# A change to a kernel

A Trainium2 kernel in raw Bass. Each change is traced through the code before it is run; then its result is given, and at the end why.

## The inputs

From the reference program:

~~~python
D_MODEL = 2048
BATCH = 1
SEQ = 256
DEPTH = 1
CHUNK = 64
Q_BLOCK = 128
ROPE_THETA = 500000.0
EPS = 1e-6
NEG_INF = -1e30
N_BRANCHES = 2
MLA_HEADS = 8
MLA_NOPE = 128
MLA_ROPE = 64
MLA_V = 128
MLA_Q_RANK = 512
MLA_KV_RANK = 256
DSA_HEADS = 8
DSA_KV_HEADS = 2
DSA_GROUP = DSA_HEADS // DSA_KV_HEADS
DSA_HEAD_DIM = 128
DSA_ROT = DSA_HEAD_DIM // 4
IDX_HEADS = 16
IDX_DIM = 64
IDX_ROT = IDX_DIM // 4
DSA_TOPK_MAX = 256
PEER_HEADS = 8
PEER_N_KEYS = 128
PEER_N_EXPERTS = PEER_N_KEYS * PEER_N_KEYS
PEER_KEY_DIM = 128
PEER_TOPK = 16
PEER_TOKEN_BLOCK = 128
IN_SIZES = (
    MLA_Q_RANK,
    MLA_KV_RANK,
    MLA_ROPE,
    DSA_HEADS * DSA_HEAD_DIM,
    DSA_KV_HEADS * DSA_HEAD_DIM,
    DSA_KV_HEADS * DSA_HEAD_DIM,
    IDX_HEADS * IDX_DIM,
    IDX_DIM,
    IDX_HEADS,
    N_BRANCHES * D_MODEL,
)
IN_WIDTH = sum(IN_SIZES)
D_MIX = D_MODEL
MLSTM_WIDTH = D_MIX // 2
MLSTM_HEADS = 4
MLSTM_HEAD_DIM = MLSTM_WIDTH // MLSTM_HEADS
MLSTM_CHUNK = 128
CONV_WIDTH = 4
def setup_inputs(seed=0):
    out = dict(first_inputs(seed))
    for name, value in second_inputs(seed + 1).items():
        if name != "x":
            out[name + "_2"] = value
    return out
def setup_inputs(seed=0):
    import zlib
    import numpy as np
    out = dict(_drawn_inputs(seed))
    spreads = {}
    factors = {}
    for name, (base, spread) in spreads.items():
        noise = np.random.default_rng([zlib.crc32(name.encode()), seed]).standard_normal(out[name].shape)
        drawn = base * np.exp(spread * noise) if base else spread * noise
        out[name] = __import__('jax').numpy.asarray(drawn.astype(out[name].dtype))
    for name, factor in factors.items():
        out[name] = (out[name] * factor).astype(out[name].dtype)
    return out
~~~

## The kernel

This version passes the check below. Parts that the changes do not touch are left out, as marked.

~~~python
import math
from contextlib import ExitStack
import numpy as np
import concourse.bass as bass
from concourse import mybir
F32 = mybir.dt.float32
F32R = mybir.dt.float32r
I32 = mybir.dt.int32
U32 = mybir.dt.uint32
ALU = mybir.AluOpType
ACT = mybir.ActivationFunctionType
AX = mybir.AxisListType
P = 128
T = 256
QT = T // P
D = 2048
KT = D // P
# ... lines 18 to 25 left out
MLA_HEADS, MLA_NOPE, MLA_ROPE, MLA_V, Q_RANK, KV_RANK = 8, 128, 64, 128, 512, 256
DSA_HEADS, DSA_KV, HEAD = 8, 2, 128
IDX_HEADS, IDX_DIM = 16, 64
# ... lines 29 to 35 left out
STAGES = [("proj1", 28), ("gates1", 32), ("branch1", 16), ("out1", 16), ("wq1", 8), ("u1", 128), ("v1", 128),
          ("z2", 41), ("out2a", 8), ("out2b", 8), ("wq2", 16), ("u2", 128), ("v2", 128)]
def tile_bases():
    base, evac, b, e = {}, {}, 0, 0
    for name, n in STAGES:
        base[name], evac[name] = b, e
        b += n
        e += 0 if name[0] == "v" else n
    return base, evac
# ... lines 45 to 72 left out
def build_two_blocks(nc, a):
    base, evac = tile_bases()
    nstage = dict(STAGES)
    with ExitStack() as ctx:
# ... lines 77 to 102 left out
        (c_n1, c_mlstm, c_n2, c_fin2, c_bias, c_half_pi, c_pair, c_eight, c_d) = (
# ... lines 104 to 150 left out
        gates, merged, x1 = [rows(76, 92), rows(0, 16)], rows(0, 16), rows(32, 48)
        merged_hl = over_work("merged_hl", 96, [P, KT, 2 * T], F32R)
        x_hl = over_work("x_hl", 0, [P, KT, 2 * T], F32R)
# ... lines 154 to 212 left out
        x_hi, x_split = sem("x_hi"), sem("x_split")
# ... lines 214 to 219 left out
        tile_out = sem("tile_out")
# ... lines 221 to 283 left out
        def tiles(eng, first, last, body):
            turns = (last - first) // 2
            if turns > 0:
                with eng.Fori(0, turns) as turn:
                    body(turn * 2 + first, 0)
                    body(turn * 2 + (first + 1), 1)
# ... lines 290 to 293 left out
        def stops_of(between, hot, n):
            inner = set(between) | {n}
            if hot:
                inner |= {hot[0], hot[0] + 2, hot[0] + GROUPS}
            return sorted(inner)
        def group_of(hot, first, i):
            if hot and hot[0] <= first < hot[0] + GROUPS:
                return i - hot[0], first - hot[0] >= 2
            return None, False
        def experts(pe, blk, split_of, gemm):
# ... lines 304 to 306 left out
            gemm(f"wq{blk}", acts=[(x_split, 16 * (blk - 1) + 4 * c + 4) for c in range(4)], src=x_hl, first_done=total_square)
            pe.wait_ge(tile_out, evac[f"u{blk}"])
# ... lines 309 to 330 left out
            def hot(g, half, wait):
# ... lines 332 to 338 left out
            gemm(f"u{blk}", between={SLOTS_TILE: turn_slots}, hot=(HOT_PE, hot), acts=split_of({1: 3, 2: 6}[blk]))
            pe.wait_ge(tile_out, evac[f"u{blk}"] + 128)
            pe.wait_ge(parts_out, GROUPS * blk)
            b = base[f"v{blk}"]
# ... lines 343 to 348 left out
                        c_h, c_l = (act_hl[:, par, lo + t * P:lo + t * P + P] for lo in (0, T))
                        pe.matmul(ps, c_h, w_hi[:, c, :], start=first, stop=False, skip_group_check=True)
                        pe.matmul(ps, c_h, w_lo[:, c, :], start=False, stop=False, skip_group_check=True)
                        mm = pe.matmul(ps, c_l, w_hi[:, c, :], start=False, stop=False, skip_group_check=True)
                    mm.then_inc(quarter_used, 1)
            out_tile(0, 0, True)
            tiles(pe, 1, 128, lambda i, u: out_tile(i, (1 + u) % 2, False))
            for c in range(4):
                pe.wait_ge(ffn_out, 8 * (blk - 1) + 2 * c + 2)
                for kk in range(4):
                    for t in range(QT):
                        mm = pe.transpose(psum[:, 2 * c + kk // 2, (kk % 2) * T + t * P:(kk % 2) * T + t * P + P],
                                          ffn[:, t, c * 512 + kk * P:c * 512 + kk * P + P], ident)
                mm.then_inc(ffn_turned, 1)
        def act_experts(act, blk, root, begin, stage, plain, split):
            if blk == 1:
                act.wait_ge(keys_clear, 1)
                act.dma_start(peer_keys1[0:64, :, 0:P], a["keys1"][0:64]).then_inc(keys_loaded, 16)
                act.dma_start(peer_keys1[64:P, :, P:T], a["keys1"][64:P]).then_inc(keys_loaded, 16)
# ... lines 368 to 374 stand in the diff
                for h in range(PEER_HEADS):
                    act.wait_ge(scores_done, u + 1)
                    act.copy(key_scores[t][:, 2 * h:2 * h + 2, :], psum[:, 2 + u % 2, 0:T].rearrange("p (q n) -> p q n", q=2)).then_inc(scores_out, 1)
                    u += 1
            act.wait_ge(x_kept, {1: 16, 2: 48}[blk])
            def exponentials():
                act.wait_ge(gate_exp_in, QT * blk)
                act.activation(ch_e, ch_e, ACT.Exp).then_inc(gate_exp, 1)
            def keep_slots():
                for t in range(QT):
                    act.wait_ge(slots_done, QT * (blk - 1) + t + 1)
                    act.copy(slots[:, :, t * P:t * P + P], psum[:, 4 + t, 0:3 * P].rearrange("p (j s) -> p j s", j=3)).then_inc(slots_ready, 1)
            def gelu(i, par):
                act.wait_ge(quarter_used, (i + base[f"u{blk}"]) * 4 + 4)
                turn = i - (par if blk == 1 else 1 - par)
                if blk == 2 or not isinstance(i, int) or i >= 2:
                    act.wait_ge(acts_stored[par], turn * 8 + 1024 * (blk - 1))
                act.activation(acts_out[:, par, :], psum[:, par, 0:T], ACT.Gelu).then_inc(tile_out, 1)
            h0 = GROUPS * (blk - 1)
# ... lines 394 to 399 left out
            stage(f"u{blk}", gelu, between={EXP_TILE: exponentials, SLOTS_TILE: keep_slots}, hot=(HOT_ACT, gather), begun=True)
            b = base[f"v{blk}"]
            act.wait_ge(quarter_used, 4 * b)
            act.wait_ge(tile_out, evac[f"u{blk}"] + 128)
# ... lines 404 to 418 left out
            if blk == 1:
                z0 = base["z2"]
# ... lines 421 to 428 left out
            if blk == 1:
                act.wait_ge(gains_made, 1)
                for c in range(4):
                    act.wait_ge(x2_ready, c + 1)
                    for k in range(4 * c, 4 * c + 4):
                        act.activation(act_hl[:, k, 0:T], x_t[:, k, :], ACT.Copy, scale=c_turn[:, k:k + 1]).then_inc(x2_hi, 1)
# ... lines 435 to 442 left out
        def dve_experts(dve, blk, link, root_of, low, stage):
            n_wq, gain = nstage[f"wq{blk}"], {1: c_ffn, 2: c_n2}[blk]
            def query_out(i, par):
                dve.wait_ge(quarter_used, (i + base[f"wq{blk}"]) * 4 + 4)
                dve.tensor_tensor(peer_q[:, i, :], psum[:, par, 0:T], stat[:, 2, :], ALU.mult).then_inc(tile_out, 1)
            def normalise_for_experts():
                root_of(3 * blk, D)
                dve.wait_ge(quarter_used, 4 * base[f"wq{blk}"])
                yield
                for c in range(4):
                    some = slice(4 * c, 4 * c + 4)
                    h = normed[c % 2]
                    for kk in range(4):
                        k = 4 * c + kk
                        ins = dve.scalar_tensor_tensor(h[:, kk, :], x1[:, k, :], gain[:, k:k + 1], stat[:, 2, :], ALU.mult, ALU.mult)
# ... lines 458 to 461 left out
                    dve.tensor_tensor(act_hl[:, some, T:2 * T], h, act_hl[:, some, 0:T].bitcast(F32), ALU.subtract).then_inc(act_ready, 1)
# ... lines 463 to 469 left out
            stage(f"wq{blk}", query_step, steps_between=range(n_wq - 1), upcoming=f"u{blk}")
# ... lines 471 to 500 left out
            def choose():
                for t in range(QT):
# ... lines 503 to 510 left out
                    dve.tensor_tensor(ch_e[:, t], ch_v, ch_v[:, :, 0:1].broadcast_to([P, PEER_HEADS, PEER_K]), ALU.subtract).then_inc(gate_exp_in, 1)
# ... lines 512 to 529 left out
            def hot(g, half, wait):
                if isinstance(g, int) and g == 0:
                    dve.wait_ge(slots_ready, 2 * blk)
                    link(dve.tensor_copy(gate_parts[:, 0, :].bitcast(F32R), slots[:, 0, :]))
                    link(dve.tensor_tensor(gate_parts[:, 1, :], slots[:, 0, :], gate_parts[:, 0, :], ALU.subtract))
# ... lines 535 to 545 left out
            stage(f"u{blk}", steps_between=choose(), between={SLOTS_TILE: finish_choice}, hot=(HOT_DVE, hot))
            b = base[f"v{blk}"]
            def lows(i, u):
                dve.wait_ge(c_hi, i + (128 * (blk - 1) + 1))
                dve.tensor_tensor(act_hl[:, u, T:2 * T], gate_e[:, i, :], act_hl[:, u, 0:T].bitcast(F32), ALU.subtract).then_inc(c_lo, 1)
                low(i + b, (b + u) % 2)
# ... lines 552 to 564 left out
            if blk == 1:
                z0 = base["z2"]
                low(z0, z0 % 2, (0, 1, 2))
# ... lines 568 to 572 left out
            def lows_of_block(c):
                dve.wait_ge(x2_ready, c + 1)
                for k in range(4 * c, 4 * c + 4):
                    dve.wait_ge(x2_hi, k + 1)
                    ins = dve.scalar_tensor_tensor(act_hl[:, k, T:2 * T], x_t[:, k, :], c_turn[:, k:k + 1],
                                                   act_hl[:, k, 0:T].bitcast(F32), ALU.mult, ALU.subtract)
                ins.then_inc(act_ready, 1)
            add_experts(0)
            for c in range(4):
                if c < 3:
                    add_experts(c + 1)
                if blk == 1:
                    if c == 2:
                        low(z0, z0 % 2, (3,))
# ... lines 587 to 690 left out
        def values_out(act, some, banks):
            for m in some:
                act.wait_ge(vt_done, m + 2 - m % 2)
                at = (m % 2) * T
                for c in range(QT):
                    ins = act.activation(v_one[:, c, m // 2, (m % 2) * P:(m % 2) * P + P], psum[:, banks[(m - some[0]) // 2], at + c * P:at + c * P + P],
                                         ACT.Copy, scale=token_root[:, c:c + 1])
# ... lines 698 to 702 left out
        def act_mlstm(act):
            def sums_out(some, banks):
                for u, bank in zip(some, banks):
                    act.wait_ge(num_done, u + 1)
                    act.copy(nums[:, u, :], psum[:, bank, 0:257]).then_inc(num_out, 1)
            def squares(some):
                for u in some:
                    act.activation(glu_gate[:, u, :], nums[:, u, 0:256], ACT.Square, accum_out=ssq[:, u:u + 1]).then_inc(sq_known, 1)
            for step in range(1, 8):
                if step == 2:
                    states_out(act, range(4, 8))
                if step == 3:
                    for c in range(QT):
                        act.wait_ge(pmt_done, c + 1)
                        act.copy(pt_m[:, 4 * c:4 * c + 4, :], psum[:, 4 + c, :].rearrange("p (h n) -> p h n", n=P)).then_inc(pmt_ready, 1)
                if step == 4:
                    sums_out(range(6), (2, 3, 6, 7, 4, 5))
                if step == 5:
# ... lines 721 to 732 stand in the diff
                    ins.then_inc(hm_ready, 1)
                yield
        def act_mix(act):
            for k in range(8):
                act.wait_ge(mix_ready, k + 1)
                act.copy(act_hl[:, k, 0:T], mix[:, k, :]).then_inc(mix_hi, 1)
        def dve_gates(dve, link, step):
            if step == 11:
                dve.wait_ge(tile_out, evac["z2"] + 9)
                link(dve.tensor_tensor(z_g[:, 0, :], z_g[:, 0, :], stat[:, 2, :], ALU.mult))
                dve.tensor_scalar(z_g[:, 0, :], z_g[:, 0, :], c_bias, None, ALU.add).then_inc(gate_bias, 1)
            if step == 13:
                dve.wait_ge(gt_done, 1)
                dve.tensor_copy(g_row, psum[:, 2, 0:T].rearrange("p (c n) -> p c n", c=QT)[:, :, 0:8]).then_inc(gate_read, 1)
                dve.wait_ge(gate_read, 1)
                dve.scalar_tensor_tensor(as_ch(soft), g_f, -1.0, g_f, ALU.mult, ALU.max).then_inc(ml_in, 1)
            if step == 15:
                dve.wait_ge(ml_out, 1)
                dve.tensor_scalar(soft, soft, 1.0, None, ALU.add).then_inc(ml_in, 1)
            if step == 17:
                dve.wait_ge(ml_out, 2)
                dve.scalar_tensor_tensor(as_ch(lf), g_f, 0.0, as_ch(soft), ALU.min, ALU.subtract).then_inc(lf_ready, 1)
            if step == 21:
# ... lines 756 to 758 left out
                link(dve.tensor_tensor(as_ch(b_v), g_li, as_ch(cum), ALU.subtract))
# ... lines 760 to 769 left out
            if step == 26:
# ... lines 771 to 777 left out
                dve.tensor_tensor(e_in[:, 0:8], m_int, m_t, ALU.subtract)
                dve.tensor_scalar(e_in[:, 8:16], m_t, -1.0, None, ALU.mult)
                dve.tensor_tensor(e_in[:, 16:20], b_v[:, 0:4], b_max, ALU.subtract)
                dve.tensor_tensor(e_in[:, 20:24], m_loc, m_new, ALU.subtract).then_inc(ml_in, 1)
# ... lines 782 to 791 left out
                                            None, ALU.mult)
                ins.then_inc(kw_ready, 1)
        def dve_mlstm(dve, link):
            for step in range(1, 8):
                if step == 2:
                    dve.wait_ge(decay_ready, 1)
                    for c in range(QT):
                        dve.wait_ge(qk_done, c + 1)
                        dve.scalar_tensor_tensor(p_m[:, 4 * c:4 * c + 4, :], psum[:, 2 + c, :].rearrange("p (h n) -> p h n", n=P), MLSTM_DIM ** -0.5,
                                                 decay[:, 4 * c:4 * c + 4, :], ALU.mult, ALU.mult).then_inc(pm_ready, 1)
                if step == 5:
                    for h in range(4):
                        dve.wait_ge(inter_done, h + 1)
                        dve.wait_ge(num_out, 5 + h)
                        dve.scalar_tensor_tensor(nums[:, 4 + h, :], psum[:, 4 + h, 0:257], s_int[:, 4 + h:5 + h], nums[:, 4 + h, :],
                                                 ALU.mult, ALU.add).then_inc(inter_out, 1)
                    dve.wait_ge(inter_out, 4)
                    total_den = nums[:, :, 256]
                    link(dve.scalar_tensor_tensor(den, total_den, -1.0, total_den, ALU.mult, ALU.max))
# ... lines 811 to 821 stand in the diff
                yield
        def dve_mix(dve):
            dve.wait_ge(o_gate_ready, 1)
            for k in range(8):
# ... lines 826 to 832 stand in the diff
                    ins.then_inc(act_ready, 1)
        def pe_s5_inputs(pe):
            for part in range(2):
                pe.wait_ge(blk_ready, part + 1)
                for half in range(2):
                    for j in range(4):
                        k = 4 * half + j
                        mm = pe.transpose(psum[:, 3 + 2 * part + half, j * P:j * P + P], b_blk[part][:, k * P:k * P + P], ident)
                    mm.then_inc(bt_done, 1)
        def block_squares(pe, c):
            pe.wait_ge(x2_square, c + 1)
            pe.wait_ge(weights_made, 16)
            for k in range(4 * c, 4 * c + 4):
                mm = pe.matmul(psum[:, SQ_BANK[4], 0:T], square_w[:, k, :], tmp[:, k, :], start=k == 0, stop=k == 15)
            if c == 3:
                mm.then_inc(sum_ready, 1)
        def pe_s5(pe):
            def drive(j):
                if j == 0:
# ... lines 852 to 858 left out
                pe.wait_ge(tile_out, evac["z2"] + j + 1)
# ... lines 860 to 940 left out
        def act_s5_steps(act):
            def sines(j):
# ... lines 943 to 948 left out
                act.activation(made[:, 0:4, :], near_t, ACT.Sin, scale=-two_pi)
                act.activation(made[:, 4:8, :], turn_t, ACT.Sin, scale=-two_pi, bias=c_half_pi).then_inc(table_ready, 1)
# ... lines 951 to 957 left out
        def act_weights(act, n):
            act.wait_ge(gains_made, 1)
            act.wait_ge(table_ready, 8)
            for k in (2 * n, 2 * n + 1):
                act.activation(square_w[:, k, :], ones, ACT.Copy, scale=c_square[:, k:k + 1]).then_inc(weights_made, 1)
# ... lines 963 to 981 left out
        def last_tap(act, k):
# ... lines 983 to 986 left out
            act.wait_ge(tile_out, evac["z2"] + 10 + k)
            act.activation(qk[:, k, :], z_qk[:, k, :], ACT.Copy, scale=c_conv[:, k, 3:4]).then_inc(tap_out, 1)
        def act_s5(act, root):
# ... lines 990 to 997 left out
            for step in range(1, 41):
                if step == 2:
                    act_s5_inputs(act)
                if step in (3, 4):
                    for j in range(4 * (step - 3), 4 * (step - 3) + 4):
                        act.activation(through[:, j, :], ident, ACT.Copy, scale=c_d[:, j:j + 1]).then_inc(through_made, 1)
# ... lines 1004 to 1011 left out
                if step == 8:
                    root(5)
                if step == 14:
                    act.wait_ge(ml_in, 1)
                    act.activation(soft, soft, ACT.Exp, scale=-1.0).then_inc(ml_out, 1)
# ... lines 1017 to 1052 left out
        def dve_s5_tables(dve, link):
# ... lines 1054 to 1069 left out
            dve.tensor_scalar(ar1, ar1, 1.0, None, ALU.subtract)
# ... lines 1071 to 1075 left out
            for out, x, y, op in ((fr, ar1, ai, ALU.add), (fi, ai, ar1, ALU.subtract)):
# ... lines 1077 to 1083 left out
            for j in range(8):
# ... lines 1085 to 1093 left out
                link(dve.scalar_tensor_tensor(near_t, near_t, magic, turn_t, ALU.subtract, ALU.subtract))
# ... lines 1095 to 1101 left out
        def dve_s5_inputs(dve, link):
# ... lines 1103 to 1106 left out
            for out, x, y, op in ((b_bar[0], b_raw[0], b_raw[1], ALU.subtract), (b_bar[1], b_raw[1], b_raw[0], ALU.add)):
# ... lines 1108 to 1129 left out
        def dve_s5(dve, link, mean_of):
# ... lines 1131 to 1148 left out
            def add_and_scan(j):
                dve.wait_ge(xs_used, j + 1)
                dve.tensor_tensor(turned[:, :, 0, :], turned[:, :, 0, :], crossed[:, :, 1, :], ALU.add)
                link(dve.tensor_tensor(turned[:, :, 1, :], turned[:, :, 1, :], crossed[:, :, 0, :], ALU.subtract))
# ... lines 1153 to 1161 left out
            def convolve(k):
                dve.wait_ge(tile_out, evac["z2"] + 10 + k)
# ... lines 1164 to 1216 left out
        def low_outputs(dve, half):
# ... lines 1218 to 1220 left out
            dve.tensor_tensor(ys_lo[:, some], z_u[:, some], ys_hi[:, some].bitcast(F32), ALU.subtract).then_inc(ys_split, 1)
        @block.sync
        def _(sp):
            def x_arrives(c):
                sp.dma_start(x_t[:, 4 * c:4 * c + 4], a["x"][:, 4 * c:4 * c + 4]).then_inc(x_loaded[c], 16)
            def acts_leave(blk, i, par):
                sp.wait_ge(tile_out, i + (evac[f"u{blk}"] + 1))
# ... lines 1228 to 1232 left out
            def stream(stage, w, between={}, beside=None, apart=0):
                b = base[stage]
# ... lines 1235 to 1255 left out
                for stop in sorted(between) + [nstage[stage]]:
                    tiles(sp, first, stop, lambda i, u: both(i, u, first))
                    if stop in between:
                        between[stop]()
                    first = stop
            def stream_experts(blk):
                def store(i, u, first):
                    if first >= STORE_LAG:
                        acts_leave(blk, i - STORE_LAG, (base[f"u{blk}"] + first + u - STORE_LAG) % 2)
                def fetch(i, u, first):
                    if first < STORE_LAG:
                        last = 128 - STORE_LAG + first
                        acts_leave(blk, last, (base[f"u{blk}"] + last) % 2)
                    if first == 0:
                        for j in range(2):
                            par = (base[f"u{blk}"] + j) % 2
# ... lines 1272 to 1279 left out
                stream(f"v{blk}", a[f"v{blk}"], between={64: lambda: residual_back(blk), 127: lambda: None}, beside=fetch, apart=STORE_LAG + 1)
# ... lines 1281 to 1286 left out
            def x_for_block1():
                sp.wait_ge(o_ready, 16)
                sp.dma_start(x1, a["x"]).then_inc(x_again, 16)
            def keep_x(blk):
                sp.wait_ge(tile_out, evac[f"wq{blk}"])
                sp.dma_start(x_mid, x1).then_inc(x_kept, 16)
            stream("branch1", a["w_branch1"], between={2: x_for_block1})
            stream("out1", a["w_out1"])
            stream("wq1", a["w_q1"], between={2: lambda: keep_x(1)})
# ... lines 1296 to 1310 left out
            def x_top():
# ... lines 1312 to 1314 left out
                sp.dma_start(x1[:, 8:16], x_mid[:, 8:16]).then_inc(x_again, 16)
            def x_rest():
                sp.wait_ge(ys_split, 2)
                sp.dma_start(x1[:, 0:8], x_mid[:, 0:8]).then_inc(x_again, 16)
            stream("z2", a["w_z2"], between={2: first_tables, **{4 * j: lambda j=j: table_back(j) for j in range(2, 8)}, 40: x_top})
            stream("out2a", a["w_out2a"], between={2: x_rest})
            stream("out2b", a["w_out2b"])
            stream("wq2", a["w_q2"], between={2: lambda: keep_x(2)})
# ... lines 1323 to 1328 left out
        def _(pe):
# ... lines 1330 to 1339 left out
            def gemm(stage, halves=1, steps_between=(), between={}, acts=(), hot=None, src=act_hl, first_done=None, chunk_done=None, half_rows=False):
                b, e = base[stage], evac[stage]
                hi, lo = src if isinstance(src, tuple) else (src[:, :, 0:T], src[:, :, T:2 * T])
                def one(i, par, wait, chunks=()):
                    if wait:
                        pe.wait_ge(tile_out, i + (e - 1))
# ... lines 1346 to 1361 left out
                for _ in steps_between:
# ... lines 1363 to 1369 left out
                def tile_and_group(i, u, first):
                    one(i, bank_of(b, first, u), True)
                    g, wait = group_of(hot, first, i)
                    if g is not None:
                        hot[1](g, (first - hot[0] + u) % 2, wait)
                for stop in stops_of(between, hot, nstage[stage]):
                    tiles(pe, first, stop, lambda i, u: tile_and_group(i, u, first))
                    if stop in between:
                        between[stop]()
# ... lines 1379 to 1389 left out
            gemm("proj1", between={9: total_of_start}, acts=split_of(1))
            pe.wait_ge(tile_out, evac["gates1"])
# ... lines 1392 to 1495 left out
            gemm("gates1", steps_between=attend())
# ... lines 1497 to 1499 left out
            gemm("z2", steps_between=pe_s5(pe), acts=split_of(4), chunk_done=lambda c: block_squares(pe, c))
            gemm("out2a", halves=2, half_rows=True, steps_between=pe_mlstm(pe), acts=[(ys_split, 1), (ys_split, 2), (ys_split, 2), (ys_split, 2)], src=(ys_hi, ys_lo))
            gemm("out2b", halves=2, half_rows=True, acts=[(act_ready, 18), (act_ready, 20), (act_ready, 20), (act_ready, 20)])
# ... lines 1503 to 1509 left out
        def _(act):
# ... lines 1511 to 1513 left out
            def root(n):
                act.wait_ge(mean_ready, n + 1)
                act.activation(stat[:, 1, :], stat[:, 0, :], ACT.Sqrt).then_inc(root_ready, 1)
# ... lines 1517 to 1524 left out
            def begin(name):
                split(base[name], base[name] % 2, base[name] > 0)
            def stage(name, leave=None, steps_between=(), between={}, begun=False, hot=None, lead=None, upcoming=None):
                b, n = base[name], nstage[name]
                if not begun:
                    begin(name)
                if lead:
                    lead(0)
                def body(i, u, first=0):
                    par = bank_of(b, first, u)
                    if lead:
                        lead(i)
                    split(i + b, par, True)
                    if leave:
                        leave(i - 1, 1 - par)
                    g, wait = group_of(hot, first, i)
                    if g is not None:
                        hot[1](g, (first - hot[0] + u) % 2, wait)
                first = 1
                for _ in steps_between:
                    body(first, first)
                    first += 1
                for stop in stops_of(between, hot, n):
                    tiles(act, first, stop, lambda i, u: body(i, u, first))
                    if stop in between:
                        between[stop]()
                    first = stop
                if upcoming:
                    begin(upcoming)
                if leave:
                    leave(n - 1, (b + n - 1) % 2)
            def plain(name, dst):
                b = base[name]
                def leave(i, par):
                    act.wait_ge(quarter_used, (i + b) * 4 + 4)
                    act.copy(dst[:, i, :], psum[:, par, 0:T]).then_inc(tile_out, 1)
                return leave
            act.wait_ge(cols_loaded, 16)
            for c in range(4):
                act.wait_ge(x_loaded[c], 16)
                for k in range(4 * c, 4 * c + 4):
                    act.activation(act_hl[:, k, 0:T], x_t[:, k, :], ACT.Copy, scale=c_mix[:, k:k + 1]).then_inc(start_hi, 1)
# ... lines 1567 to 1581 left out
            stage("proj1", plain("proj1", proj), between={10: lambda: root(0), 11: more_loads, 20: rope_sines}, begun=True)
            root(1)
            root(2)
# ... lines 1585 to 1600 left out
            def relus(batch):
# ... lines 1602 to 1606 left out
                act.activation(relu[:, 0:512 * n], psum[:, lo:lo + n, :].rearrange("p b n -> p (b n)"), ACT.Relu,
                               scale=IDX_DIM ** -0.5).then_inc(relu_done, 1)
# ... lines 1609 to 1634 left out
            def gate_leave(i, par):
                act.wait_ge(quarter_used, (i + base["gates1"]) * 4 + 4)
                act.copy(gates[i // 16][:, i % 16, :], psum[:, par, 0:T]).then_inc(tile_out, 1)
            stage("gates1", gate_leave, steps_between=attend(), upcoming="branch1")
            act.wait_ge(tile_out, evac["branch1"])
            def open_gates(i):
                act.wait_ge(proj_scaled, i + (N_PROJ1 + 17))
                for g in gates:
                    ins = act.activation(g[:, i, :], g[:, i, :], ACT.Sigmoid)
                ins.then_inc(gates_ready, 1)
            stage("branch1", begun=True, lead=open_gates)
            stage("out1")
            act_experts(act, 1, root, begin, stage, plain, split)
            act.dma_start(flat(127, 128), a["tri"]).then_inc(masks_loaded, 16)
            act.dma_start(glu_raw, a["glu"]).then_inc(glu_loaded, 16)
            z_plain = plain("z2", z)
            def z_leave(i, par):
                if i == 0:
                    root(4)
                if i == 8 or 25 <= i < 33:
                    if i in (8, 25):
                        act.wait_ge(tile_out, evac["z2"] + i)
                    z_plain(i, par)
            stage("z2", z_leave, steps_between=act_s5(act, root), begun=True, upcoming="out2a")
            smooth(act, 7)
# ... lines 1660 to 1668 stand in the diff
        def _(pool):
            pool.wait_ge(act_ready, 4)
            for k in range(16):
                to = start_sq if k else start_total
                pool.tensor_tensor(to[:, 0, :], x_t[:, k, :], x_t[:, k, :], ALU.mult).then_inc(start_tile, 1)
                if k:
                    pool.wait_ge(start_tile, 2 * k)
                    pool.tensor_tensor(start_total[:, 0, :], start_total[:, 0, :], start_sq[:, 0, :], ALU.add).then_inc(start_tile, 1)
                    pool.wait_ge(start_tile, 2 * k + 1)
            pool.wait_ge(root_known, 1)
            for m in range(N_PROJ1):
                pool.wait_ge(tile_out, m + 1)
                pool.tensor_tensor(proj[:, m, :], proj[:, m, :], start_root, ALU.mult).then_inc(proj_scaled, 1)
            for i in range(32):
                pool.wait_ge(tile_out, evac["gates1"] + i + 1)
                g = gates[i // 16][:, i % 16, :]
                pool.tensor_tensor(g, g, start_root, ALU.mult).then_inc(proj_scaled, 1)
            for blk in range(2):
                for k in range(16):
                    pool.wait_ge(tile_out, evac["out1"] + k + 1 if blk == 0 else evac["out2b"] + k // 2 + 1)
                    to = sq_one if k else sq_total
                    pool.tensor_tensor(to[:, 0, :], x1[:, k, :], x1[:, k, :], ALU.mult).then_inc(sq_tile, 1)
# ... lines 1691 to 1706 left out
        def _(dve):
# ... lines 1708 to 1723 left out
                mean_of(n, dim, EPS)
                dve.wait_ge(root_ready, n + 1)
                link(dve.reciprocal(stat[:, 2, :], stat[:, 1, :]))
            def scaled(dst):
                return dve.tensor_tensor(dst, dst, stat[:, 2, :].unsqueeze(1).broadcast_to([P, dst.shape[1], T]), ALU.mult)
            def split_act(src, used, norm=False, begun=None):
                if used:
                    dve.wait_ge(quarter_used, used)
                for c in range(4):
                    some = slice(4 * c, 4 * c + 4)
                    if norm:
                        link(scaled(src[:, some]))
                    link(dve.tensor_copy(act_hl[:, some, 0:T], src[:, some]))
                    dve.tensor_tensor(act_hl[:, some, T:2 * T], src[:, some], act_hl[:, some, 0:T].bitcast(F32), ALU.subtract).then_inc(act_ready, 1)
                    if begun and c == 0:
                        low(base[begun], base[begun] % 2)
            def low(T0, par, quarters=(0, 1, 2, 3)):
                for c in quarters:
# ... lines 1742 to 1748 stand in the diff
                def body(i, u, first=0):
                    par = bank_of(b, first, u)
                    low(i + b, par)
                    if leave:
                        leave(i - 1, 1 - par)
                    g, wait = group_of(hot, first, i)
                    if g is not None:
                        hot[1](g, (first - hot[0] + u) % 2, wait)
                first = 1
                for _ in steps_between:
                    body(first, first)
                    first += 1
                for stop in stops_of(between, hot, n):
                    assert first <= stop
                    if hot and first == hot[0]:
                        body(first, 0, first)
                        body(first + 1, 1, first)
                    else:
                        tiles(dve, first, stop, lambda i, u: body(i, u, first))
# ... lines 1768 to 1773 stand in the diff
                    leave(n - 1, (b + n - 1) % 2)
            dve.wait_ge(cols_loaded, 16)
            for c in range(4):
                dve.wait_ge(x_loaded[c], 16)
                for k in range(4 * c, 4 * c + 4):
                    dve.wait_ge(start_hi, k + 1)
                    ins = dve.scalar_tensor_tensor(act_hl[:, k, T:2 * T], x_t[:, k, :], c_mix[:, k:k + 1],
                                                   act_hl[:, k, 0:T].bitcast(F32), ALU.mult, ALU.subtract)
                ins.then_inc(act_ready, 1)
                dve.wait_ge(hi_ready, c + 1)
                dve.tensor_tensor(w_lo[:, c, :], raw[:, c // 2, (c % 2) * 512:(c % 2) * 512 + 512],
                                  w_hi[:, c, :].bitcast(F32), ALU.subtract).then_inc(lo_ready, 1)
            def angles():
                dve.wait_ge(pos_loaded, 16)
                link(dve.tensor_copy(pos_f[:, 0, :], pos_i[:, 0, :].bitcast(I32)))
                for kind in range(3):
                    ins = dve.tensor_scalar(rope_s[:, kind, :], pos_f[:, 0, :], c_freq[:, kind:kind + 1], None, ALU.mult)
                link(ins)
# ... lines 1792 to 1799 left out
            stage("proj1", between={10: root_of_start, 12: angles, 14: lambda: reduce_angle(dve, link, rope_s, turns), 17: fold})
# ... lines 1801 to 1851 left out
            def shift(p):
# ... lines 1853 to 1856 left out
                scale = ((MLA_NOPE + MLA_ROPE) if br == 0 else HEAD) ** -0.5
                for t in range(QT):
                    at, nk = P * t, P * (t + 1)
                    ins = dve.scalar_tensor_tensor(s_sb[:, p % 3, at:at + nk], psum[:, 2 + p % 2, at:at + nk], scale,
# ... lines 1861 to 1889 left out
            stage("gates1", steps_between=attend(), begun=False)
            dve.wait_ge(o_ready, 16)
            split_act(o_heads, 4 * base["branch1"], begun="branch1")
            def merge(i, par):
                dve.wait_ge(quarter_used, (i + base["branch1"]) * 4 + 4)
# ... lines 1895 to 1900 left out
                ins.then_inc(tile_out, 1)
                dve.wait_ge(tile_out, i + (evac["branch1"] + 1))
# ... lines 1903 to 1906 left out
                dve.tensor_tensor(merged_hl[:, i, T:2 * T], merged[:, i, :], merged_hl[:, i, 0:T].bitcast(F32),
                                  ALU.subtract).then_inc(merged_split, 1)
            stage("branch1", merge, upcoming="out1")
            dve.memset(peer_keys1, 0.0).then_inc(keys_clear, 1)
            def residual(blk, gain):
                name, done = f"out{blk}", 16 * (blk - 1)
                def leave(i, par):
                    dve.wait_ge(quarter_used, (i + base[name]) * 4 + 4)
                    dve.tensor_tensor(x1[:, i, :], psum[:, par, 0:T], x1[:, i, :], ALU.add).then_inc(tile_out, 1)
                    dve.wait_ge(tile_out, i + (evac[name] + 1))
                    g = gain[:, bass.ds(i, 1)]
                    dve.tensor_scalar(x_hl[:, i, 0:T], x1[:, i, :], g, None, ALU.mult).then_inc(x_hi, 1)
                    dve.wait_ge(x_hi, i + (done + 1))
                    dve.scalar_tensor_tensor(x_hl[:, i, T:2 * T], x1[:, i, :], g, x_hl[:, i, 0:T].bitcast(F32), ALU.mult,
                                             ALU.subtract).then_inc(x_split, 1)
                return leave
            dve.wait_ge(x_again, 16)
            stage("out1", residual(1, c_ffn), upcoming="wq1")
            dve_experts(dve, 1, link, root_of, low, stage)
            def z_leave(i, par):
                if i == 0:
                    mean_of(4, D, EPS * EPS)
                    dve.wait_ge(root_ready, 5)
                    dve.reciprocal(stat[:, 2, :], stat[:, 1, :]).then_inc(block_root, 1)
                    dve.wait_ge(block_root, 1)
                if i == 8 or 25 <= i < 33:
                    return
                if i == 40:
                    low_outputs(dve, 1)
                dve.wait_ge(quarter_used, (i + base["z2"]) * 4 + 4)
                if i in (9, 33):
                    dve.wait_ge(tile_out, evac["z2"] + i)
                dve.tensor_tensor(z[:, i, :], psum[:, par, 0:T], stat[:, 2, :], ALU.mult).then_inc(tile_out, 1)
            stage("z2", z_leave, steps_between=dve_s5(dve, link, mean_of), upcoming="out2a")
            def first_half(i, par):
# ... lines 1942 to 1970 stand in the diff
            for c in range(4):
                scaled(xb[:, 4 * c:4 * c + 4]).then_inc(block_in, 1)
TWO_PI = [6.28125, 0.0019340515136718750, 1.2556659146e-6]
def reduce_angle(dve, link, angle, turns):
    magic = 12582912.0
    link(dve.tensor_scalar(turns, angle, 1 / (2 * math.pi), magic, ALU.mult, ALU.add))
    link(dve.tensor_scalar(turns, turns, magic, None, ALU.subtract))
    for part in TWO_PI:
        link(dve.scalar_tensor_tensor(angle, turns, -part, angle, ALU.mult, ALU.add))
    link(dve.tensor_scalar(angle, angle, 3.1415925, -3.1415925, ALU.min, ALU.max))
def weight_tiles(w):
    m = w.shape[1] // P
    return np.ascontiguousarray(w.reshape(2, 8, P, m, P).transpose(3, 0, 2, 1, 4).reshape(m, 2, P, 1024))
def by_rows(w, k):
    return np.ascontiguousarray(w.reshape(k, P, -1).transpose(1, 0, 2))
def lay_out(i):
    x = {k: np.asarray(v) for k, v in i.items()}
    col = lambda v: v.reshape(-1, P).T
    mats, freq, mask = rope_and_masks()
    w = x["w_in"][0]
    cut = lambda lo, hi: w[:, lo:hi]
# ... lines 1992 to 2051 left out
~~~

## The check

Each version is built for the chip and then run in the instruction-level simulator with its race detector on. The run must end, and the outputs must be finite and agree with the reference within bounds. A version can fail by a data race, a semaphore race, a deadlock, NaN or inf, wrong values, a read of memory that it has not written, or a refusal by the build. The simulator fills memory that was never written with NaN and refuses most reads of bytes that still belong to an earlier tile.

## Change 1, to the kernel above

~~~diff
--- before.py
+++ after.py
@@ -368,7 +368,7 @@
             else:
                 act.wait_ge(act_ready, 20)
                 act.dma_start(peer_keys2, a["keys2"]).then_inc(keys_loaded, 16)
-            stage(f"wq{blk}", between={2: lambda: root(3 * blk)})
+            stage(f"wq{blk}", between={2: lambda: root(3 * blk)}, begun=blk == 2)
             begin(f"u{blk}")
             u = 16 * (blk - 1)
             for t in range(QT):
@@ -721,12 +721,12 @@
                     sums_out((6, 7), (2, 3))
                     act.wait_ge(num_out, 4)
                     squares(range(4))
-                if step == 6:
                     act.wait_ge(inter_out, 4)
                     squares(range(4, 8))
-                if step == 7:
+                if step == 6:
                     act.wait_ge(ml_in, 4)
                     act.activation(rt, ms, ACT.Sqrt).then_inc(ml_out, 1)
+                if step == 7:
                     act.wait_ge(scale_known, 1)
                     for u in range(8):
                         ins = act.activation(nums[:, u, 0:256], nums[:, u, 0:256], ACT.Copy, scale=token_scale[:, u:u + 1])
@@ -811,11 +811,10 @@
                     link(dve.tensor_tensor(den, den, e_out[:, 8:16], ALU.max))
                     link(dve.reciprocal(r_den, den))
                     link(dve.tensor_tensor(den_sq, r_den, r_den, ALU.mult))
-                if step == 6:
                     dve.wait_ge(sq_known, 8)
                     link(dve.tensor_tensor(ms, ssq, den_sq, ALU.mult))
                     dve.tensor_scalar(ms, ms, 1.0 / MLSTM_DIM, EPS, ALU.mult, ALU.add).then_inc(ml_in, 1)
-                if step == 7:
+                if step == 6:
                     dve.wait_ge(ml_out, 4)
                     link(dve.reciprocal(token_scale, rt))
                     dve.tensor_tensor(token_scale, token_scale, r_den, ALU.mult).then_inc(scale_known, 1)
@@ -826,7 +825,8 @@
                 dve.wait_ge(hmt_done, k // 2 + 1)
                 dve.scalar_tensor_tensor(mix[:, k, :], psum[:, 2 + k // 2, (k % 2) * T:(k % 2) * T + T], c_mlstm[:, k:k + 1], z_o[:, k, :],
                                          ALU.mult, ALU.mult).then_inc(mix_ready, 1)
-            for k in range(8):
+        def dve_mix_lows(dve, some):
+            for k in some:
                 dve.wait_ge(mix_hi, k + 1)
                 ins = dve.tensor_tensor(act_hl[:, k, T:2 * T], mix[:, k, :], act_hl[:, k, 0:T].bitcast(F32), ALU.subtract)
                 if k % 2:
@@ -1660,9 +1660,13 @@
             states_out(act, range(4))
             act.wait_ge(tile_out, evac["out2a"])
             act.activation(z_o, z_o, ACT.Sigmoid).then_inc(o_gate_ready, 1)
-            stage("out2a", steps_between=act_mlstm(act), begun=True, upcoming="out2b")
+            stage("out2a", steps_between=act_mlstm(act), begun=True)
             act_mix(act)
-            stage("out2b", begun=True)
+            def high_out(i, par):
+                act.wait_ge(tile_out, i + (evac["out2b"] + 1))
+                for k in (2 * i, 2 * i + 1):
+                    act.activation(x_hl[:, k, 0:T], x1[:, k, :], ACT.Copy, scale=c_n2[:, k:k + 1]).then_inc(x_hi, 1)
+            stage("out2b", high_out, steps_between=range(7), upcoming="wq2")
             act_experts(act, 2, root, begin, stage, plain, split)
             root(7)
         @block.gpsimd
@@ -1742,7 +1746,7 @@
                     dve.wait_ge(hi_ready, T0 * 4 + (c + 1))
                     dve.tensor_tensor(w_lo[:, c, :], raw[:, 2 * par + c // 2, (c % 2) * 512:(c % 2) * 512 + 512],
                                       w_hi[:, c, :].bitcast(F32), ALU.subtract).then_inc(lo_ready, 1)
-            def stage(name, leave=None, steps_between=(), between={}, begun=True, hot=None, upcoming=None):
+            def stage(name, leave=None, steps_between=(), between={}, begun=True, hot=None, upcoming=None, turn=None):
                 b, n = base[name], nstage[name]
                 if not begun:
                     low(b, b % 2)
@@ -1768,6 +1772,8 @@
                     if stop in between:
                         between[stop]()
                     first = stop
+                if turn:
+                    turn()
                 if upcoming:
                     low(base[upcoming], base[upcoming] % 2)
                 if leave:
@@ -1942,29 +1948,38 @@
                 m = (2 * i + 8) % 16
                 dve.wait_ge(x_again, 48 if i < 4 else 64)
                 dve.wait_ge(output_root_known, 1)
-                if i == 7:
-                    dve_mix(dve)
                 for k in (m, m + 1):
                     dve.scalar_tensor_tensor(x1[:, k, :], x1[:, k, :], c_fin[:, k:k + 1], output_root, ALU.mult, ALU.mult).then_inc(x1_scaled, 1)
                 dve.wait_ge(x1_scaled, 2 * i + 2)
                 dve.wait_ge(quarter_used, (i + base["out2a"]) * 4 + 4)
                 two = x1[:, m:m + 2].rearrange("p k t -> p (k t)")
                 dve.tensor_tensor(two, psum[:, par, :], two, ALU.add).then_inc(tile_out, 1)
+                if i == 6:
+                    dve_mix(dve)
+            def turn_to_memory():
+                b = base["out2b"]
+                dve_mix_lows(dve, range(4))
+                low(b, b % 2, (0,))
+                dve_mix_lows(dve, range(4, 8))
+                low(b, b % 2, (1, 2, 3))
+            def low_out(i):
+                for k in (2 * i, 2 * i + 1):
+                    g = c_n2[:, k:k + 1]
+                    dve.wait_ge(x_hi, 16 + k + 1)
+                    dve.scalar_tensor_tensor(x_hl[:, k, T:2 * T], x1[:, k, :], g, x_hl[:, k, 0:T].bitcast(F32), ALU.mult, ALU.subtract).then_inc(x_split, 1)
             def second_half(i, par):
                 dve.wait_ge(quarter_used, (i + base["out2b"]) * 4 + 4)
                 two = x1[:, 2 * i:2 * i + 2].rearrange("p k t -> p (k t)")
                 if i == 0:
                     dve.wait_ge(tile_out, evac["out2b"])
                 dve.tensor_tensor(two, psum[:, par, :], two, ALU.add).then_inc(tile_out, 1)
-                dve.wait_ge(tile_out, i + (evac["out2b"] + 1))
-                for k in (2 * i, 2 * i + 1):
-                    g = c_n2[:, k:k + 1]
-                    dve.tensor_scalar(x_hl[:, k, 0:T], x1[:, k, :], g, None, ALU.mult).then_inc(x_hi, 1)
-                for k in (2 * i, 2 * i + 1):
-                    g = c_n2[:, k:k + 1]
-                    dve.wait_ge(x_hi, 16 + k + 1)
-                    dve.scalar_tensor_tensor(x_hl[:, k, T:2 * T], x1[:, k, :], g, x_hl[:, k, 0:T].bitcast(F32), ALU.mult, ALU.subtract).then_inc(x_split, 1)
-            stage("out2a", first_half, steps_between=dve_mlstm(dve, link), upcoming="out2b")
+                if i:
+                    dve.wait_ge(tile_out, i + evac["out2b"])
+                    low_out(i - 1)
+                if i == 7:
+                    dve.wait_ge(tile_out, i + (evac["out2b"] + 1))
+                    low_out(i)
+            stage("out2a", first_half, steps_between=dve_mlstm(dve, link), turn=turn_to_memory)
             stage("out2b", second_half, steps_between=range(7), upcoming="wq2")
             dve_experts(dve, 2, link, root_of, low, stage)
             root_of(7, D)
~~~

### Trace

1. The hunks in order.
- `act_experts`: stage `wq{blk}` gets `begun=blk == 2`.
- `act_mlstm`: `squares(range(4, 8))` with its `inter_out` wait moves to step 5, and the square root to step 6 (`inter_out`, `sq_known`, `ml_in`, `ml_out`).
- `dve_mlstm`: the `ms` work moves to step 5, `token_scale` to step 6.
- `dve_mix`: its second loop becomes `dve_mix_lows(dve, some)` (`mix_hi`, `act_ready`, `act_hl`).
- ACT tail: out2a loses `upcoming`; out2b begins itself, gains `high_out` (writes `x_hl` highs, increments `x_hi`) and `upcoming="wq2"`.
- DVE `stage`: a `turn` hook before `upcoming`.
- DVE out2 stages: `dve_mix` moves from the head of `first_half(7)` to the tail of `first_half(6)`; `turn_to_memory`, `low_out` and a new `second_half`.

2. Is every weight tile split exactly once? On ACT, out2a ends without `begin("out2b")`. After `act_mix`, `stage("out2b", ...)` has `begun=False` and calls `begin(name)`. Then `steps_between=range(7)` runs body(1) to body(7), `first` becomes 8, and the only stop is 8, so `tiles(act, 8, 8, ...)` has `turns` 0. Next `begin("wq2")` runs, then `high_out(7, ...)`. Block 2's wq stage is entered with `begun` true, block 1's still begins itself. On DVE, out2b tile 0 gets quarter 0 and then quarters 1 to 3 in `turn_to_memory`; `stage("out2b", second_half, ...)` keeps the default `begun=True`. Each tile is handled once, in quarter order.

3. Can mLSTM step 5 lock up? A step's code runs before body of that number. ACT step 5: `sums_out((6, 7), (2, 3))` brings `num_out` to 8, squares 0 to 3, then `act.wait_ge(inter_out, 4)`. DVE step 5 waits `inter_done` h+1 and `num_out` 5+h, up to 8, which ACT has given before it blocks, and raises `inter_out` to 4. ACT then squares 4 to 7, `sq_known` reaches 8, and DVE passes `dve.wait_ge(sq_known, 8)`. Does PE need ACT's tile 5 split before `inter_done`? PE's lines are omitted, but in the passing version DVE already waited for `inter_done` before its own `low` of tile 5. PE could not finish tile 5 without that, so the products do not sit behind it.

4. Steps 6 and 7. `ml_in` is 3 after the gates (steps 13, 15, 26) and 4 at DVE step 5. ACT step 6 waits 4 and raises `ml_out` to 4. DVE step 6 waits 4 and raises `scale_known`. ACT step 7 waits 1 and scales `nums`. No wait points to a later step of the other engine. The in-place scaling touches columns 0:256, and DVE's denominator read used column 256; `ssq` was complete before `ms`.

5. The moved `dve_mix`. In body(7) DVE does `low` of tile 7, then `first_half(6, ...)`, whose `i == 6` branch calls it. It waits `hmt_done` up to 4. ACT issues `hm_ready` in step 7, with `scale_known` already given. If PE transposes before tile 7, nothing is missing. If after, tile 7 needs `low` of tile 7 (done), ACT's split of tile 7 (after step 7, no DVE wait among the printed ones), and `tile_out` at `i + (e - 1)`, e+6, while seven tiles are already added. It proceeds either way.

6. What order was lost by the move? Formerly `low(out2b tile 0)` came first, and its `hi_ready` implied that PE had used out2a tile 7. Now `mix` may be written while PE still reads `ys_hi` and `ys_lo` for tile 7, unless the transposes come later. This matters only if `mix` shares bytes with those. The allocation lines are left out, so no overlap can be shown. `act_hl`, which `act_mix` writes, is not the source of out2a: `src=(ys_hi, ys_lo)`. The ys tiles are filled during z2 while PE reads `act_hl`, so they cannot be the same bytes.

7. `turn_to_memory`: DVE has already made all eight `mix_ready`. ACT runs `act_mix`, eight `mix_hi`, without waiting on DVE's lows, then splits out2b tile 0. DVE lows 0 to 3 raise `act_ready` by two to 18, quarter 0 follows, lows 4 to 7 make 20, then the other quarters. PE waits `(act_ready, 18), (act_ready, 20), ...`. These agree.

8. `first_half(7)` now follows. Does PE overwrite its bank? The base of out2a is 28+32+16+16+8+128+128+41 = 397, so tile 7 sits in bank 404 % 2 = 0; out2b starts at 405, bank 1. PE tile 0 waits `tile_out` at e-1, which is out2a's tile 6 added, and tile 6 used bank 1. The banks differ. PE tile 1 in bank 0 waits for `evac["out2b"]`, which includes tile 7.

9. out2b by hand. ACT body(1): split tile 1, then `high_out(0)` waits evac+1. DVE body(1): `low` tile 1 (its `hi_ready` is already issued), `second_half(0)` adds tile 0 and increments; no `low_out`. ACT writes highs 0 and 1, `x_hi` 18. Body(2): DVE adds tile 1, waits evac+1, then `low_out(0)` waits 17 and 18. Body(5): DVE adds tile 4, `low_out(3)` waits up to 24, given by ACT's `high_out(3)` in its body(4). End: ACT runs `begin("wq2")` before `high_out(7)`, so DVE's `low` for wq2 gets its `hi_ready`; PE tile 7 needs `tile_out` evac+6, given in DVE body(6). DVE adds tile 7, increments, does `low_out(6)` (30), waits evac+8, then `low_out(7)` (32). No cycle.

10. Are the new accesses ordered? ACT reads `x1[:, k, :]` after the `tile_out` of the very add that wrote it. DVE's `low_out(i - 1)` waits both that `tile_out` and `x_hi`. The Trainium skill's VectorE page warns that a same-engine read after write needs a semaphore; here the waits remain, shifted by one tile, with i = 7 closing itself. PE reads `x_hl` after `x_split` 16+4c+4, raised by DVE after it saw ACT's `x_hi`.

11. Is `x_hi` mixed? Its first 16 increments are DVE's, each waited on by DVE in out1; the next 16 are ACT's alone. Earlier users of the work rows under `x_hl`: DVE wrote the highs at the same point formerly; ACT now starts behind the same DVE increments, after every out2a tile. PE's older reads are behind `quarter_used`.

12. Legality: `ACT.Copy` with a `[P, 1]` pointer scale into an F32R slice has the form used for `act_hl`, and the Trainium skill's ScalarE page allows per-partition scale operands. `c_n2` is a loaded column, and ACT has waited `cols_loaded`. The lows subtract the rounded highs, so the split stays exact.

13. Keys: `act.wait_ge(act_ready, 20)` and the `peer_keys2` load now come after out2b on ACT. That is later than before, and `act_ready` 20 is reached by then without the load. `root(6)` waits for sums that depend on DVE's `tile_out`, not on ACT.

14. Forecast: the counts, banks and orders close. The riskiest new access is ACT's write of `x_hl` highs from `x1`, closed by `act.wait_ge(tile_out, i + (evac["out2b"] + 1))` and, towards DVE, `dve.wait_ge(x_hi, 16 + k + 1)`. A possible overlap of `mix` with the ys tiles remains unseen. A pass is expected.

Verdict before the run: it passes the check (chance of passing: 80 in 100).

### Result

The version passed the check. It also gave the right result on a Trainium2 chip.

## Why change 1 passed

A near version deadlocked:

~~~text
DeadlockException: Deadlock detected!
simulate(): machine quiescent with 38 timeline(s) still parked — deadlock:
  core 0 I-1187: parked on SemWait { wait: SyncWait { sync_type: semaphore, id: 129, ant_name: Some("tile_out"), wait_mode: sem_ge_imm, wait_value: Some(285), wait_reg: None }, receive_overhead_ns: 0 }
  core 0 I-14421: parked on SemWait { wait: SyncWait { sync_type: semaphore, id: 129, ant_name: Some("tile_out"), wait_mode: sem_ge_imm, wait_value: Some(285), wait_reg: None }, receive_overhead_ns: 8 }
[cut]
~~~

From that version to this one:

~~~diff
--- before.py
+++ after.py
@@ -369,5 +369,5 @@
                 act.wait_ge(act_ready, 20)
                 act.dma_start(peer_keys2, a["keys2"]).then_inc(keys_loaded, 16)
-            stage(f"wq{blk}", between={2: lambda: root(3 * blk)})
+            stage(f"wq{blk}", between={2: lambda: root(3 * blk)}, begun=blk == 2)
             begin(f"u{blk}")
             u = 16 * (blk - 1)
@@ -1667,5 +1667,5 @@
                 for k in (2 * i, 2 * i + 1):
                     act.activation(x_hl[:, k, 0:T], x1[:, k, :], ACT.Copy, scale=c_n2[:, k:k + 1]).then_inc(x_hi, 1)
-            stage("out2b", high_out, steps_between=range(7))
+            stage("out2b", high_out, steps_between=range(7), upcoming="wq2")
             act_experts(act, 2, root, begin, stage, plain, split)
             root(7)
~~~

The easiest place to break was the end of `out2b`. On DVE `stage`, `low(base[upcoming], ...)` stands before `leave(n - 1, ...)`: DVE waits for `hi_ready` of the first `wq2` tile before `second_half(7)` adds the last `out2b` tile. `high_out(7)` on ACT waits for that addition, `tile_out` at 7 + 277 + 1 = 285. So ACT must issue the first `wq2` split before `high_out(7)`. `upcoming="wq2"` does this, because ACT's `stage` also runs `begin(upcoming)` before its last `leave`; `begun=blk == 2` then keeps that tile from being split twice.

In the near version the split stood in the next stage, after `high_out(7)`. ACT waited for DVE's addition and DVE for ACT's split. The message shows two timelines parked on `tile_out` 285, which fits. It names no engine, and several printed waits have that value, among them ACT's in `high_out(7)`, Pool's `evac["out2b"] + k // 2 + 1` for the last tile, and that of the sync queue in `keep_x(2)`, `evac["wq2"]`. Which two of them are shown is not settled by the printed part. The DVE side is not in the printed part.

Before the change ACT had no `leave` in `out2b`, so nothing on ACT waited for DVE's last tile there. The deciding rule, that a wait must not precede the increment it indirectly needs on its own queue, comes from the code.

The trace in hindsight. Step 9 decided it: "ACT runs `begin("wq2")` before `high_out(7)`" is the very order whose absence deadlocked the near version.

Step 13 is false where it says the sums depend on "DVE's `tile_out`, not on ACT": the `tile_out` increments of `out2b` follow PE products that need ACT's splits. It does no harm, since ACT has issued `high_out(7)` by then. The same step is also wrong that the key load "now" comes after out2b on ACT: `act_experts` followed that stage before the change too, and what is new in front of the load is `high_out` with its waits and the first `wq2` split.

Step 6 rests on left-out allocation lines, and its claim about when the ys tiles are filled is partly a guess. Step 3 rests on omitted PE lines. The pass under the race detector, and the right result on the chip, leave no sign of the `mix` and ys overlap doubted in steps 6 and 14.

To carry over. When a stage's evacuation gains a wait on another engine's last tile, check on both engines whether the next stage's first split is issued before or after that last evacuation, and that it is issued exactly once.
